# A change to a kernel

A Trainium2 kernel in raw Bass. Each change is traced through the code before it is run; then its result is given, and at the end why.

## The inputs

From the reference program:

~~~python
D_MODEL = 2048
BATCH = 1
SEQ = 256
DEPTH = 1
HEAD_DIM = 128
HEADS = 4
GROUP_W = HEADS * HEAD_DIM
D_MIX = 4 * GROUP_W
N_SOFTMAX_HEADS = 2 * HEADS
MLSTM_CHUNK = 64
MLSTM_CONV = 4
MOBA_BLOCK = 256
MOBA_TOPK = 3
MOBA_QC = 16
RET_CHUNK = 128
NSA_CMP_LEN = 32
NSA_CMP_STRIDE = 16
NSA_SEL_BLOCK = 64
NSA_SEL_TOPN = 4
NSA_WINDOW = 512
NSA_QC = 32
WIN_QBLOCK = 128
N_GROUPS = 4
EXPERTS_PER_GROUP = 8
N_EXPERTS = N_GROUPS * EXPERTS_PER_GROUP
TOP_K_IN_GROUP = 2
D_EXPERT = 512
MOE_BLOCK = 128
NORM_EPS = 1e-6
NEG = -1e30
BIG = 1e9
D_IN = sum(w for _, w in IN_LAYOUT)
kernel_name = 'hybrid_mlstm_moba_retnet_nsa_hmoe'
_drawn_inputs = setup_inputs
def setup_inputs(seed: int = 0) -> dict:
    key = jax.random.key(seed)
    keys = iter(jax.random.split(key, 40))
    def nrm(shape, scale):
        return jax.random.normal(next(keys), shape, jnp.float32) * scale
    L, D, H, DH = DEPTH, D_MODEL, HEADS, HEAD_DIM
    f_bias = jnp.linspace(3.0, 6.0, H, dtype=jnp.float32)[None, :] + nrm((L, H), 0.1)
    return {
        'x': nrm((BATCH, SEQ, D), 1.0),
        'c': nrm((BATCH, D), 1.0),
        'norm1_g': 1.0 + nrm((L, D), 0.02),
        'norm2_g': 1.0 + nrm((L, D), 0.02),
        'ada_w': nrm((L, D, 6 * D), 0.5 * D ** -0.5),
        'ada_b': nrm((L, 6 * D), 0.01),
        'w_in': nrm((L, D, D_IN), D ** -0.5),
        'mlstm_gate_b': jnp.stack([nrm((L, H), 0.1), f_bias], axis=1),
        'mlstm_conv_w': nrm((L, MLSTM_CONV, 2 * GROUP_W), MLSTM_CONV ** -0.5),
        'mlstm_out_g': 1.0 + nrm((L, DH), 0.02),
        'moba_qk_g': 1.0 + nrm((L, 2, DH), 0.02),
        'ret_out_g': 1.0 + nrm((L, DH), 0.02),
        'nsa_q_g': 1.0 + nrm((L, DH), 0.02),
        'nsa_k_g': 1.0 + nrm((L, 3, DH), 0.02),
        'nsa_cmp_pos': nrm((L, 2, NSA_CMP_LEN, DH), 0.02),
        'nsa_cmp_w1': nrm((L, 2, NSA_CMP_LEN * DH, DH), (NSA_CMP_LEN * DH) ** -0.5),
        'nsa_cmp_w2': nrm((L, 2, DH, DH), DH ** -0.5),
        'w_out': nrm((L, D_MIX, D), D_MIX ** -0.5),
        'router_g_w': nrm((L, D, N_GROUPS), D ** -0.5),
        'router_g_b': nrm((L, N_GROUPS), 0.01),
        'router_e_w': nrm((L, D, N_EXPERTS), D ** -0.5),
        'router_e_b': nrm((L, N_EXPERTS), 0.01),
        'exp_w1': nrm((L, N_EXPERTS, D, D_EXPERT), D ** -0.5),
        'exp_w3': nrm((L, N_EXPERTS, D, D_EXPERT), D ** -0.5),
        'exp_w2': nrm((L, N_EXPERTS, D_EXPERT, D), D_EXPERT ** -0.5),
    }
def setup_inputs(seed=0):
    import zlib
    import numpy as np
    out = dict(_drawn_inputs(seed))
    spreads = {}
    factors = {'norm1_g': 7.024,
     'norm2_g': 5.386,
     'ada_b': 5.35,
     'mlstm_out_g': 8.0,
     'moba_qk_g': 8.0,
     'ret_out_g': 8.0,
     'nsa_q_g': 8.0,
     'nsa_k_g': 8.0,
     'nsa_cmp_pos': 8.0,
     'router_g_b': 8.0,
     'router_e_b': 8.0}
    for name, (base, spread) in spreads.items():
        noise = np.random.default_rng([zlib.crc32(name.encode()), seed]).standard_normal(out[name].shape)
        drawn = base * np.exp(spread * noise) if base else spread * noise
        out[name] = jnp.asarray(drawn.astype(out[name].dtype))
    for name, factor in factors.items():
        out[name] = (out[name] * factor).astype(out[name].dtype)
    return out
~~~

## The kernel

This version passes the check below. Parts that the changes do not touch are left out, as marked.

~~~python
from contextlib import ExitStack
import numpy as np
import concourse.bass as bass
from concourse import mybir
F32 = mybir.dt.float32
I32 = mybir.dt.int32
ALU = mybir.AluOpType
ACT = mybir.ActivationFunctionType
AX = mybir.AxisListType.X
P = 128
D = 2048
T = 256
TT = T // P
# ... lines 14 to 17 left out
NE = 32
NG = 4
EPG = NE // NG
# ... lines 21 to 45 left out
N_FIRST = CONST['alibi'][0]
N_EARLY = CONST['decay'][0]
# ... lines 48 to 53 left out
EARLY = ('m_q', 'n_kc', 'n_vc', 'n_q')
# ... lines 55 to 60 left out
ORDER = [('extras', 0), ('sums_31', 'n_ks'), ('sums_24', 'n_ks'), ('blocks', 0), ('gates', 0),
         ('chunk', 'n_ks'), ('corners', 'n_ks'), ('norm', 'n_q'), ('sums_31', 'n_vs'), ('cmp_hid', 0),
         ('sums_24', 'n_vs'), ('turn', 'n_q'),
         ('chunk', 'n_vs'), ('ada', (8, 0)), ('ada', (8, 1)), ('sums_31', 'n_kw'), ('cmp_out', 0), ('sums_24', 'n_kw'),
         ('norm', 'n_ks'), ('cmp_kT', 0),
         ('chunk', 'n_kw'), ('ada', (9, 0)), ('ada', (9, 1)), ('sums_31', 'n_vw'), ('cmp_scores', 0), ('sums_24', 'n_vw'),
         ('turn', 'n_ks'),
         ('chunk', 'n_vw'), ('ada', (10, 0)), ('ada', (10, 1)), ('sums_31', 'm_v'), ('cmp_pT', 0), ('sums_24', 'm_v'),
         ('norm', 'n_kw'), ('cmp_pv', 0),
         ('chunk', 'm_v'), ('ada', (11, 0)), ('ada', (11, 1)), ('corners', 'm_v'), ('ada', (12, 0)), ('scores', 'slc'), ('conv', 'm_q'),
         ('turn', 'n_kw'),
         ('chunk', 'm_k'), ('ada', (12, 1)), ('ada', (13, 0)), ('turn_p', 'slc'), ('sums_31', 'm_o'), ('sums_24', 'm_o'),
         ('pv', 'slc'), ('conv', 'm_k'),
         ('chunk', 'm_o'), ('sums_31', 'b_v'), ('scores', 'win'), ('sums_24', 'b_v'), ('exp', 'win'), ('turn_p', 'win'),
         ('chunk', 'b_v'), ('ada', (13, 1)), ('ada', (14, 0)), ('sums_31', 'r_v'), ('pv', 'win'), ('sums_24', 'r_v'),
         ('m_decay', 0),
         ('chunk', 'r_v'), ('ada', (14, 1)), ('ada', (15, 0)), ('sums_31', 'b_q'), ('turn_y', 'n'), ('sums_24', 'b_q'),
         ('m_scores', 0),
         ('chunk', 'b_q'), ('ada', (15, 1)), ('ada', (16, 0)), ('sums_31', 'b_k'), ('m_pv', 0), ('sums_24', 'b_k'),
         ('norm', 'b_q'), ('m_out', 0), ('early', 'b_k'), ('turn', 'b_q'),
         ('chunk', 'b_k'), ('ada', (16, 1)), ('ada', (17, 0)), ('corners', 'b_k'), ('turn_y', 'm'), ('norm', 'b_k'),
         ('turn', 'b_k'),
         ('chunk', 'r_q'), ('ada', (17, 1)), ('ada', (18, 0)), ('sums_31', 'r_k'), ('ada_sum', 16), ('scores', 'moba'),
         ('ada_sum', 17), ('sums_24', 'r_k'), ('turn_p', 'moba'),
         ('chunk', 'r_k'), ('ada', (18, 1)), ('ada', (19, 0)), ('sums_31', 'r_g'), ('pv', 'moba'), ('sums_24', 'r_g'),
         ('turn', 'r_k'),
         ('chunk', 'r_g'), ('ada', (19, 1)), ('ada', (20, 0)), ('r_scores', 0), ('ada', (20, 1)), ('corners', 'r_g'),
# ... lines 88 to 92 left out
def order_of_pe():
    placed, waiting = [], []
    for step, arg in ORDER:
        if (step, arg) in BETWEEN_HALVES:
            waiting.append((step, arg))
        elif step == 'chunk' and arg in BEHIND_FIVE:
            placed += [('first_half', arg), *waiting, ('to_five', arg), BEHIND_FIVE[arg], ('from_five', arg)]
            waiting = []
        elif step == 'chunk':
            placed += [('first_half', arg), *waiting, ('second_half', arg)]
            waiting = []
        elif step not in ('sums_31', 'sums_24', 'corners', 'early', 'm_out', 'norm', 'exp') and (
                (step, arg) not in BEHIND_FIVE.values()):
# ... lines 106 to 110 left out
CHUNKS = list(EARLY) + [a for s, a in ORDER if s == 'chunk']
# ... lines 112 to 116 left out
def weight_stream():
    items = []
    for n in range(N_PAIRED):
        items += [('ada', n, 0), ('ada', n, 1)]
    for step, arg in ORDER:
        if step == 'ada':
            items.append(('ada', *arg))
        elif step in ('chunk', 'cmp_hid'):
            items += [('cmp' if step == 'cmp_hid' else step, arg, 0), ('cmp' if step == 'cmp_hid' else step, arg, 1)]
    for n in range(D // 512):
        items += [('wout', n, 0), ('wout', n, 1)]
        items += [('ada', *half) for half in ADA_BEHIND.get(n, ())]
    return items
STREAM = weight_stream()
CMP_STEPS = ('hid_summed', 'cmp_projected', 'kc_turned', 'cmp_scores_done', 'cmp_p_turned', 'cmp_pv_done')
RING = 5
HALF = 8 * 512
PER_GROUP = 24
EXPERT_BASE = len(STREAM)
def by_vector(item):
    return item[0] == 'ada'
def halves_used(i):
    v = sum(by_vector(STREAM[j]) for j in range(i))
    return i - v, v
FIRST_FILLS = [len(range(i, EXPERT_BASE, RING)) for i in range(RING)]
SLOT_OF = [*range(10), *range(7), *range(4), 7, 8, 9]
# ... lines 143 to 149 stand in the diff
    "xT_turned2", "diag_ready", "rows_summed", "c_ready", "early_used", "early_turned", "early_full0", "early_full1", "early_full2", "early_full3", "ada_half_used", "g1_copied", "chunk_copied", "h_ready",
    "misc_loaded", "extras_done", "zx_ready", "gates_turned", "gates_read", "blocks_ready",
    "hid_ready", "cmp_steps_done", "kc_normed", "turned_ready", "kct_ready", "sums_ready", "sums_moved",
    "cmp_exp", "cmp_pT_ready", "products_done", "normed", "kc_read", "vc_ready",
    "cmp_scores_read", "scores_read", "m_o_read", "turned", "cmp_y", "o_read", "exp_done",
    "p_turned", "pT_ready", "o_done", "gate_rows_ready", "hsel_ready", "m_cols_turned", "conv_done",
    "m_scores_done", "m_p_ready", "r_p_ready", "m_pv_done",
    "r_pv_done", "m_cols_read", "m_args_ready", "x1_ready", "router_done", "wr_ready", "hid_parts", "corner_copied", "g2_summed", "g2_ready", "part_ready", "first_ready", "counted", "y_ready", "y_turned", "yT_ready", "mask_ready",
    "places_done", "g_ready", "y_added", "gathered", "g_turned", "xt_act", "xt_dve", "gt_ready", "round_shifted", "part_copied",
    "h_turned", "hT_ready", "y_copied", "scattered", "x_loaded0", "x_loaded1", "late_loaded", "c_tanh", "x_squared", "gains_ready",
    "gate_tanh_m", "gate_tanh_r", "n_gate_tanh", "f_abs", "f_exp", "f_one", "f_ln", "gelu_arg", "gelu_tanh",
    "cmp_arg", "cmp_e", "nmax_ready", "conv_sum", "conv_tanh", "enm_ready", "m_decay_ready", "x1_squared", "shift_products", "shift_logits", "shift_read",
    "group_arg", "group_exp", "pair_arg", "pair_exp", "e_ready", "dve_step", "r_o_read",
    "dve_loop_step",
)
def constants():
    c = np.zeros((P, NCONST), np.float32)
    def put(name, a):
        o, w = CONST[name]
        c[:, o:o + w] = np.asarray(a, np.float32).reshape(P, w)
    p = np.arange(P)
    put('ident', np.eye(P))
# ... lines 172 to 190 left out
def build_program(nc, a, out):
    with ExitStack() as ctx:
# ... lines 193 to 196 left out
        ring = [sb(f"ring{s}", HALF) for s in range(RING)]
# ... lines 198 to 226 left out
        W = psum("W", 2048)
        M = psum("M", 1536)
        A = psum("A", 512)
        hT = buf_h[:].rearrange("p (k t) -> p k t", k=KT)
        x1 = buf_h[:].rearrange("p (a d) -> p a d", a=TT)
# ... lines 232 to 288 left out
        pos = sm(TT * (NE + 4))
        gate = sm(TT * (NE + 4))
        rt = sm(40)
        corner = small[:, used[0] - 256:used[0]]
        sem = {name: ctx.enter_context(nc.semaphore(name)) for name in SEMAPHORES}
        slot_full = [sem[f"slot_full{s}"] for s in range(RING)]
        half_used = sem["half_used"]
        def chunk_no(name):
            return CHUNKS.index(name) + 1
        def item_done(eng, kind, arg):
            if arg in EARLY:
                eng.wait_ge(sem["early_used"], KT)
            else:
                eng.wait_ge(half_used, halves_used(STREAM.index((kind, arg, 1)) + 1)[0])
# ... lines 303 to 305 left out
        def halves_of(name):
            return [STREAM.index(('wout', int(name[3:]), hf) if name[:3] == 'out' else ('chunk', name, hf))
                    for hf in range(2)]
        def quarters_of(name):
            a, b = (ring[i % RING] for i in halves_of(name))
# ... lines 311 to 319 left out
        def corners_step(name):
            if ('corners', name) in ORDER:
                return ORDER.index(('corners', name))
            return ORDER.index(('sums_24', CHUNKS[CHUNKS.index(name) + 1]))
        def chunk_psum(name):
            if name[:3] == 'out':
                o = (int(name[3:]) + 1) % 2 * 1024
                return W[:, o:o + 1024]
            if name == 'n_q':
                return M[:, 0:1024]
            o = 1024 * ((CHUNKS.index(name) + 1) % 2)
            return W[:, o:o + 1024]
        def psum_free(name):
            n = CHUNKS.index(name)
# ... lines 334 to 338 left out
        ysb = consts[:, N_FIRST:N_EARLY]
        Gm = tmp[:, 0:256].rearrange("p (a q j) -> p a q j", a=TT, q=4)
        Gg = tmp[:, 256:512].rearrange("p (a q j) -> p a q j", a=TT, q=4)
        GT = tmp[:, 512:768]
# ... lines 343 to 354 left out
        expert_ring = [(Zpad[:, 8192:12288], sem["more_full1"], 0), (PPY[:], sem["more_full2"], 0)]
        expert_ring += [(ring[i % RING][:], slot_full[i % RING], FIRST_FILLS[i % RING])
                        for i in range(EXPERT_BASE - RING, EXPERT_BASE)]
        expert_ring.insert(4, (Zpad[:, 4096:8192], sem["more_full0"], 0))
        expert_ring.append((Zpad[:, 0:4096], sem["more_full3"], 0))
        expert_ring.append((last_slot, sem["more_full4"], 0))
        def expert_arrives(eng, it, j):
            place, full, before = expert_ring[SLOT_OF[j]]
            eng.wait_ge(full, 16 * SLOT_OF.count(SLOT_OF[j]) * it + 16 * (before + SLOT_OF[:j + 1].count(SLOT_OF[j])))
# ... lines 364 to 366 left out
        def load_rounds(eng):
            eng.wait_ge(sem["rounds_ready"], 1)
# ... lines 369 to 371 left out
        def _(sp):
            def early_rows(k):
                if k >= 4:
                    sp.wait_ge(sem["early_used"], k - 3)
                sp.dma_start(early[k % 4], a['early'][k]).then_inc(sem[f"early_full{k % 4}"], 16)
            sp.dma_start(cols[:], a['cols']).then_inc(sem["first_loaded"], 16)
            sp.dma_start(consts[:, 0:2 * P], a['consts'][:, 0:2 * P]).then_inc(sem["first_loaded"], 16)
            for tt in range(TT):
                sp.dma_start(xs[:, tt, :], a['x'][0, tt * P:tt * P + P, :]).then_inc(sem[f"x_loaded{tt}"], 16)
            for i in range(EXPERT_BASE):
                kind, arg, hf = STREAM[i]
                if i >= RING:
                    pe_halves, dve_halves = halves_used(i - RING + 1)
                    if by_vector(STREAM[i - RING]):
                        sp.wait_ge(sem["ada_half_used"], dve_halves)
                    else:
                        sp.wait_ge(half_used, pe_halves)
                sp.dma_start(ring[i % RING][:], a['stream'][i]).then_inc(slot_full[i % RING], 16)
                if kind == 'ada' and arg < N_PAIRED:
                    early_rows(2 * arg + hf)
            def expert_half(g, j):
# ... lines 393 to 397 left out
                sp.dma_start(place, w[4 * g + q, hf]).then_inc(full, 16)
            for j in range(PER_GROUP):
                if j == 0:
                    sp.wait_ge(sem["y_ready"], MIXED.index("r") + 1)
                elif j == 1:
                    sp.wait_ge(sem["y_turned"], MIXED.index("r") + 1)
                elif j == 4:
                    sp.wait_ge(sem["products_done"], products_before('out2') + 5)
                elif 2 <= j < 8:
                    i = EXPERT_BASE - RING + j - (2 if j < 4 else 3)
                    pe_halves, dve_halves = halves_used(i + 1)
                    if by_vector(STREAM[i]):
                        sp.wait_ge(sem["ada_half_used"], dve_halves)
                    else:
                        sp.wait_ge(half_used, pe_halves)
                elif j == 8:
                    sp.wait_ge(sem["router_done"], 1)
                elif j == 9:
                    sp.wait_ge(sem["x1_squared"], 5)
                    sp.wait_ge(sem["g2_summed"], 1)
                elif j >= EXPERT_SLOTS:
                    sp.wait_ge(half_used, PE_BASE + j - halves_since(j) + 1)
                expert_half(0, j)
            rounds = load_rounds(sp)
            with sp.Fori(1, rounds * (NE // 4)) as it:
                for j in range(PER_GROUP):
                    sp.wait_ge(half_used, PER_GROUP * it + (PE_BASE + j - halves_since(j) + 1))
                    expert_half(it % (NE // 4), j)
# ... lines 426 to 432 stand in the diff
        def _(pool):
            pool.memset(minus_half, -0.5).then_inc(sem["exponent_ready"], 1)
            pool.wait_ge(sem["exponent_ready"], 1)
            def rsqrt(v):
                return pool.tensor_tensor(v, v, minus_half[0:v.shape[0], 0:v.shape[1]], ALU.pow)
            pool.wait_ge(sem["x_squared"], 1)
            pool.tensor_scalar(rsx, ssx, 1.0 / D, EPS, ALU.mult, ALU.add).then_inc(sem["x_ms"], 1)
            pool.wait_ge(sem["x_ms"], 1)
            rsqrt(rsx).then_inc(sem["x_rstd"], 1)
            pool.wait_ge(sem["h_ready"], KT)
            pool.dma_start(consts[:, N_FIRST:N_EARLY], a['consts'][:, N_FIRST:N_EARLY]).then_inc(sem["late_loaded"], 16)
            n_att = 0
            for step, arg in ORDER:
                if step == 'cmp_out':
                    pool.wait_ge(sem["kc_ms"], 1)
                    rsqrt(rsc[0:60, :]).then_inc(sem["kc_rstd"], 1)
                elif step == 'norm':
                    pool.wait_ge(sem["norm_ms"], 8 * NORMS.index(arg) + 8)
                    pool.tensor_scalar(rst, ss, 1.0 / DH, EPS, ALU.mult, ALU.add).then_inc(sem["norm_mean"], 1)
                    pool.wait_ge(sem["norm_mean"], NORMS.index(arg) + 1)
                    rsqrt(rst).then_inc(sem["norm_rstd"], 1)
                elif step in ('m_out', 'r_pv'):
                    pool.wait_ge(sem[f"y_{step[0]}_ms"], 1)
                    rsqrt(rsy).then_inc(sem[f"y_{step[0]}_rstd"], 1)
                elif step == 'scores':
                    n_att += 1
                    if arg == 'slc':
                        pool.wait_ge(sem["scores_done"], n_att)
                        o, w = CONST['negmask']
                        pool.dma_start(negmask, a['consts'][:, o:o + w]).then_inc(sem["negmask_loaded"], 16)
                    elif arg == 'win':
                        pool.wait_ge(sem["scores_done"], n_att)
                        o, w = CONST['decay']
                        pool.dma_start(Z[:, 3072:4096], a['consts'][:, o:o + w]).then_inc(sem["decay_loaded"], 16)
                elif step == 'r_scores':
# ... lines 468 to 486 stand in the diff
            def half_arrives():
                i = half[0]
                pe.wait_ge(slot_full[i % RING], 16 * (i // RING + 1))
                return ring[i % RING]
            def half_done(ins):
                ins.then_inc(half_used, 1)
                half[0] += 1
            def turn_x():
                for b in range(4):
                    if b == 0:
                        pe.wait_ge(sem["c_ready"], 4)
                        pe.wait_ge(sem["xhat_ready1"], 2)
                    if b >= 2:
                        pe.wait_ge(sem["xT_copied1"], b - 1)
                    for k in range(4):
                        for tt in range(TT):
                            o = (b % 2) * 1024 + k * T + tt * P
                            ins = pe.transpose(W[:, o:o + P], xs[:, tt, (4 * b + k) * P:(4 * b + k + 1) * P], ident)
                    ins.then_inc(sem["xT_turned1"], 1)
            def c_by_row():
                for b in range(4):
                    pe.wait_ge(sem["diag_ready"], b + 1)
                    pe.matmul(W[:, 512 * b:512 * b + 512], ones, g1b[:, 512 * b:512 * b + 512],
                              start=True, stop=True).then_inc(sem["rows_summed"], 1)
            def g1_by_row(n):
# ... lines 512 to 514 left out
                pe.matmul(A[:], ones, g1_diag[n % 2][:], start=True, stop=True).then_inc(sem["rows_summed"], 1)
            def early_turned(name, k, w, first):
                for h in range(H):
                    if name == 'm_q':
                        dst = M[:, 1024 + h * T:1024 + h * T + T] if h < 2 else A[:, (h - 2) * T:(h - 2) * T + T]
# ... lines 520 to 550 left out
            def seven_products(name, begin, end):
# ... lines 552 to 563 left out
                for i in range(begin, end):
# ... lines 565 to 578 left out
                    elif i == 3:
                        pe.wait_ge(sem["sums_ready"], sums_before(name) + 4)
                        product(r2, S1, w12, False).then_inc(half_used, 1)
# ... lines 582 to 589 left out
                    else:
                        pe.wait_ge(sem["corner_copied"], 5 * s + 4)
                        product(r1, h22, w21, False).then_inc(half_used, 1)
# ... lines 593 to 613 left out
            for step, arg in PE_ORDER:
# ... lines 615 to 733 left out
                elif step == 'pv':
# ... lines 735 to 737 left out
                    for h in range(H):
                        pt = PB[:, h * 384:h * 384 + 384]
                        d = slice(h * DH, h * DH + DH)
# ... lines 741 to 771 left out
                elif step in ('m_pv', 'r_pv'):
# ... lines 773 to 776 left out
                    for h in range(H):
                        d = slice(h * DH, h * DH + DH)
# ... lines 779 to 800 left out
            def turn_x1(n, tiles):
# ... lines 802 to 804 left out
                for k in tiles:
                    for tt in range(TT):
                        o = k % 4 * T + tt * P
                        ins = pe.transpose(M[:, o:o + P], x1[:, tt, k * P:k * P + P], ident)
                ins.then_inc(sem["xT_turned2"], 1)
            def router_wide(n):
# ... lines 811 to 813 left out
                for k in range(4 * n, 4 * n + 4):
                    o = k % 2 * 64
                    ins = pe.matmul(A[o:o + 64, 0:T], wr[:, 64 * k:64 * k + 64], h2T[:, k, :],
# ... lines 817 to 827 left out
            for n in range(D // 512):
                o = (n + 1) % 2 * 1024
                if n < 2:
                    pe.wait_ge(sem["chunk_copied"], len(CHUNKS) - 1 + n)
                else:
                    pe.wait_ge(sem["x1_ready"], n - 1)
                if n == 3:
                    for c in range(2):
                        w = half_arrives()
                        for kk in range(KT):
                            for tt in range(TT):
                                p0 = o + 512 * c + 256 * tt
                                ins = pe.matmul(W[:, p0:p0 + 256], YT[:, kk, tt * P:tt * P + P],
# ... lines 841 to 849 left out
                for hf in range(2 if n == 0 else 0):
# ... lines 851 to 855 left out
                    for k in range(8):
# ... lines 857 to 862 left out
                        for tt in range(TT):
                            kk = 8 * hf + k
                            ins = pe.matmul(W[:, o + tt * 512:o + tt * 512 + 512], YT[:, kk, tt * P:tt * P + P],
# ... lines 866 to 879 left out
            pe.wait_ge(sem["part_ready"], 2)
            pe.wait_ge(sem["shift_read"], 1)
            for tt in range(TT):
                pe.matmul(M[:, 1024 + 64 * tt:1060 + 64 * tt], rpart[:, tt * P:tt * P + P], const('selr')[:, 0:36],
                          start=(tt == 0), stop=False, skip_group_check=True)
            router_by_token(3, range(12, 14))
            router_by_token(4, range(14, 16)).then_inc(sem["router_done"], 1)
            pe.wait_ge(sem["diag_ready"], 9)
            for c in range(4):
                ins = pe.matmul(W[:, 512 * c:512 * c + 512], ones, g2_diag[:, 512 * c:512 * c + 512], start=True, stop=True)
            ins.then_inc(sem["g2_summed"], 1)
            pe.wait_ge(sem["mask_ready"], 1)
            pe.matmul(M[:, 0:2 * NE], tri, mask, start=True, stop=True)
            pe.matmul(M[:, NE:2 * NE], ones, mask[:, 0:NE], start=False, stop=True,
                      skip_group_check=True).then_inc(sem["places_done"], 1)
            pe.matmul(M[:, 512:512 + NE], ones, mask[:, 0:NE], start=True, stop=False)
            pe.matmul(M[:, 512:512 + NE], ones, mask[:, NE:2 * NE], start=False,
                    stop=True).then_inc(sem["counted"], 1)
            def gather(hf):
                for b in range(2 * hf, 2 * hf + 2):
                    for k in range(4 * b, 4 * b + 4):
                        for tt in range(TT):
                            ins = pe.matmul(W[:, k * P:k * P + P], xs[:, tt, k * P:k * P + P],
# ... lines 903 to 917 stand in the diff
                                    start=True, stop=True)
                return ins
            pe.wait_ge(sem["first_ready"], 1)
            pe.wait_ge(sem["xhat_ready2"], 1)
            pe.wait_ge(sem["g2_ready"], 1)
            gather(0)
            rounds = load_rounds(pe)
            with pe.Fori(0, rounds) as r:
                with pe.Fori(0, NE // 4) as g:
                    it = 8 * r + g
# ... lines 928 to 938 stand in the diff
                                pe.wait_ge(sem["xt_act"], 2 * it + (hf + 1))
                                pe.wait_ge(sem["xt_dve"], 2 * it + (hf + 1))
                            w = expert_arrives(pe, it, 6 * q + i)
                            for k in range(8):
                                kk = 8 * hf + k
                                j = k % 4
                                ins = pe.matmul(M[32 * j:32 * j + 32, 512 * w13:512 * w13 + 512],
                                                XT[:, kk, 32 * q:32 * q + 32], w[:, 512 * k:512 * k + 512],
                                                start=(kk < 4), stop=(kk >= KT - 4))
                            ins.then_inc(half_used, 1)
                            if i == (3 if q == 0 else 2):
                                if q == 1:
                                    pe.wait_ge(sem["gt_ready"], it + 2)
                                pe.wait_ge(sem["part_copied"], 8 * it + (2 * q + 1))
                                sum_and_turn(h1T).then_inc(sem["h_turned"], 1)
                        pe.wait_ge(sem["part_copied"], 8 * it + (2 * q + 2))
                        sum_and_turn(h3T).then_inc(sem["h_turned"], 1)
                        pe.wait_ge(sem["hT_ready"], 4 * it + q + 1)
                        pe.wait_ge(sem["y_copied"], 16 * it + 4 * q + 16)
                        for hf in range(2):
                            w = expert_arrives(pe, it, 6 * q + 4 + hf)
                            for c2 in range(2):
                                c = 2 * hf + c2
                                for m in range(4):
                                    ins = pe.matmul(A[32 * m:32 * m + 32, :], hTs[:, 32 * c:32 * c + 32],
# ... lines 964 to 984 stand in the diff
            act.activation(cs[:, 0:16], cols_a[:, CA_C:CA_C + 16], ACT.Tanh, scale=0.5).then_inc(sem["c_tanh"], 1)
            act.wait_ge(sem["x_loaded0"], 16)
            act.activation(tmp[:], xs[:, 0, :], ACT.Square, accum_out=ssx[:, 0:1])
            act.wait_ge(sem["x_loaded1"], 16)
            act.activation(pad[:, 0:D], xs[:, 1, :], ACT.Square, accum_out=ssx[:,
                    1:2]).then_inc(sem["x_squared"], 1)
            act.wait_ge(sem["x_rstd"], 1)
            for tt in range(TT):
                act.activation(xs[:, tt, :], xs[:, tt, :], ACT.Copy, scale=rsx[:, tt:tt + 1]).then_inc(
                    sem["xhat_ready1"], 1)
            for b in range(4):
                act.wait_ge(sem["xT_turned1"], b + 1)
                act.activation(buf_h[:, b * 1024:(b + 1) * 1024], W[:, (b % 2) * 1024:(b % 2) * 1024 + 1024],
                               ACT.Copy).then_inc(sem["xT_copied1"], 1)
            act.dma_start(wx, a['wx']).then_inc(sem["misc_loaded"], 16)
            act.dma_start(w2c, a['w2c']).then_inc(sem["misc_loaded"], 16)
            act.dma_start(consts[:, 2 * P:N_FIRST], a['consts'][:, 2 * P:N_FIRST]).then_inc(sem["misc_loaded"], 16)
            for name in EARLY:
                if name == 'n_q':
                    item_done(act, 'chunk', name)
                else:
                    act.wait_ge(sem["early_turned"], KT)
                if name == 'm_q':
                    act.activation(padv[:, 0, 0:2, 3:T + 3], M[:, 1024:1536].rearrange("p (h t) -> p h t", h=2), ACT.Copy)
                    act.activation(padv[:, 0, 2:4, 3:T + 3], A[:].rearrange("p (h t) -> p h t", h=2),
# ... lines 1010 to 1014 left out
            def copy_corner(name, i):
# ... lines 1016 to 1021 left out
                else:
                    act.wait_ge(half_used, halves_used(halves_of(name)[int(i == 4)] + 1)[0])
# ... lines 1024 to 1028 left out
            for step, arg in ORDER:
# ... lines 1030 to 1055 left out
                elif step == 'chunk' and arg in SEVEN:
# ... lines 1057 to 1075 left out
                elif step == 'chunk':
                    item_done(act, 'chunk', arg)
# ... lines 1078 to 1115 left out
                elif step == 'ada_sum':
# ... lines 1117 to 1119 left out
                    act.activation(g1b[:, 512 * c:512 * c + 512], A[:], ACT.Copy).then_inc(sem["g1_copied"], 1)
# ... lines 1121 to 1155 left out
            def square_sums(n, d):
# ... lines 1157 to 1159 left out
                for tt in range(TT):
                    ins = act.activation(junk[tt][:, 0:d.stop - d.start], x1[:, tt, d], ACT.Square,
# ... lines 1162 to 1169 left out
            square_sums(0, slice(0, 512))
# ... lines 1171 to 1173 left out
            square_sums(1, slice(512, 1024))
# ... lines 1175 to 1177 left out
            square_sums(2, slice(1024, 1536))
            keep_turned(2, 8, 12)
            square_sums(3, slice(1536, 1792))
            keep_turned(3, 12, 14)
            act.wait_ge(sem["part_ready"], 1)
            act.activation(rpart, A[:, 0:T], ACT.Copy).then_inc(sem["part_ready"], 1)
            square_sums(4, slice(1792, 2048))
            keep_turned(4, 14, 16)
            act.wait_ge(sem["x1_rstd"], 1)
            act.activation(xs[:, 0, :], x1[:, 0, :], ACT.Copy, scale=rsx[:, 0:1])
            act.activation(xs[:, 1, :], x1[:, 1, :], ACT.Copy, scale=rsx[:, 1:2]).then_inc(sem["xhat_ready2"], 1)
            act.wait_ge(sem["g2_summed"], 1)
            for m in range(4):
                ins = act.activation(g2c[32 * m:32 * m + 32, :], W[32 * m:32 * m + 32, 512 * m:512 * m + 512], ACT.Copy)
                if m % 2 == 1:
                    ins.then_inc(sem["g2_ready"], 1)
            def dress_tokens(n, hf):
                act.wait_ge(sem["gathered"], 4 * n + (2 * hf + 1))
                for k in range(8 * hf, 8 * hf + 4):
                    ins = act.activation(XT[:, k, :], W[:, k * P:k * P + P], ACT.Identity,
                                         scale=gsc[:, KT + k:KT + k + 1],
                                         bias=modc[:, 3 * KT + k:3 * KT + k + 1])
                ins.then_inc(sem["xt_act"], 1)
# ... lines 1201 to 1205 left out
            rounds = load_rounds(act)
            with act.Fori(0, rounds) as r:
                with act.Fori(0, NE // 4) as g:
                    it = 8 * r + g
                    for q in range(4):
                        if q == 0:
                            dress_tokens(it, 1)
                        act.wait_ge(half_used, PER_GROUP * it + (PE_BASE + 6 * q + (3 if q == 0 else 2)))
                        act.activation(part, M[:, 0:512], ACT.Copy).then_inc(sem["part_copied"], 1)
                        act.wait_ge(sem["h_turned"], 8 * it + (2 * q + 1))
                        if q == 0:
                            act.wait_ge(sem["g_ready"], it + 1)
                        act.activation(ee, h1T, ACT.Tanh, scale=0.5).then_inc(sem["e_ready"], 1)
                        act.wait_ge(half_used, PER_GROUP * it + (PE_BASE + 6 * q + 4))
                        act.activation(part, M[:, 512:1024], ACT.Copy).then_inc(sem["part_copied"], 1)
                        if q == 0:
                            act.wait_ge(sem["g_turned"], it + 1)
                            act.activation(GT, turned_G, ACT.Copy).then_inc(sem["gt_ready"], 1)
                        if q == 3:
                            dress_tokens(it + 1, 0)
        @block.vector
        def _(dve):
# ... lines 1228 to 1231 left out
            def tt_op(o, x, y, op):
                return dve.tensor_tensor(o, x, y, op)
# ... lines 1234 to 1251 left out
            for b in range(4):
                dve.wait_ge(sem["rows_summed"], b + 1)
                dve.tensor_copy(c_rows[:, 512 * b:512 * b + 512], W[:, 512 * b:512 * b + 512]).then_inc(sem["c_ready"], 1)
# ... lines 1255 to 1267 left out
            def ada_half(n, hf):
                i = STREAM.index(('ada', n, hf))
                dve.wait_ge(slot_full[i % RING], 16 * (i // RING + 1))
                to, first = ada_columns(n, hf)
                for j in range(2):
                    w = ring[i % RING][:, D * j:D * j + D]
                    ins = dve.tensor_tensor_reduce(w, w, c_rows[:], 1.0, first[:, j:j + 1], ALU.mult, ALU.add, to[:, j:j + 1])
                ins.then_inc(sem["ada_half_used"], 1)
            def ada_halves_by(n):
                return halves_used(STREAM.index(('ada', n, 1)) + 1)[1]
# ... lines 1278 to 1295 left out
            def sums_31(name):
                s = ALL_SEVEN.index(name)
                w11, w12, w21, w22 = quarters_of(name)
                for i in halves_of(name):
                    dve.wait_ge(slot_full[i % RING], 16 * (i // RING + 1))
# ... lines 1301 to 1372 left out
            for step, arg in ORDER:
                if step == 'sums_31':
                    sums_31(arg)
                elif step == 'sums_24':
                    before = CHUNKS[CHUNKS.index(arg) - 1]
# ... lines 1378 to 1429 left out
                elif step == 'cmp_hid':
                    item_done(dve, 'cmp', 0)
# ... lines 1432 to 1525 left out
                elif step == 'conv':
                    w = int(arg == 'm_k')
                    acc, pd = heads(tslot[arg]), padv[:, w]
                    if w == 0:
                        item_done(dve, 'cmp', 0)
# ... lines 1531 to 1607 left out
            def residual(n, w_ap, d):
                if n > 0:
                    dve.wait_ge(sem["x1_ready"], n)
                else:
                    dve.wait_ge(sem["x_again"], 16)
# ... lines 1613 to 1619 left out
                tt_op(x1[:, :, d], x1[:, :, d], t3, ALU.add).then_inc(sem["x1_ready"], 1)
# ... lines 1621 to 1625 left out
            for n in range(3):
                if n > 0:
                    corners(f'out{n}')
                    residual(n, tmp[:, 0:1024], slice(512 * n, 512 * n + 512))
                if n < 2:
                    sums_24(f'out{n + 1}')
                if n == 0:
                    item_done(dve, 'wout', n)
                    residual(n, W[:, 1024:2048], slice(0, 512))
# ... lines 1635 to 1648 left out
            dve.wait_ge(half_used, halves_used(STREAM.index(('wout', 3, 0)) + 1)[0])
            residual(3, W[:, 0:512], slice(1536, 1792))
            dve.wait_ge(sem["ada_half_used"], halves_used(EXPERT_BASE)[1])
            diagonals(g2_diag, g2_cols).then_inc(sem["diag_ready"], 1)
            item_done(dve, 'wout', 3)
            residual(4, W[:, 512:1024], slice(1792, 2048))
# ... lines 1655 to 1661 left out
            dve.wait_ge(sem["router_done"], 1)
# ... lines 1663 to 1709 left out
            pos3 = pos.rearrange("p (a n) -> p a n", a=TT)
# ... lines 1711 to 1715 left out
            tt_op(pos3[:, :, 0:NE], M[:, 0:2 * NE].rearrange("p (a n) -> p a n", a=TT),
                  mask.rearrange("p (a n) -> p a n", a=TT), ALU.mult).then_inc(sem["dve_step"], 1)
            dve.wait_ge(sem["dve_step"], step_no())
            tt_op(Gm, column(pos3, 0), iob, ALU.is_equal).then_inc(sem["first_ready"], 1)
            dve.wait_ge(sem["counted"], 1)
            dve.tensor_reduce(rt[:, 34:35], M[:, 512:512 + NE], AX, ALU.max).then_inc(sem["dve_step"], 1)
# ... lines 1722 to 1724 left out
            dve.tensor_scalar(cnt_i[:], cnt_i[:], 5, None, ALU.logical_shift_right).then_inc(sem["rounds_ready"], 1)
            def dress_tokens(n, hf):
                dve.wait_ge(sem["gathered"], 4 * n + (2 * hf + 2))
                for k in range(8 * hf + 4, 8 * hf + 8):
                    ins = dve.tensor_scalar(XT[:, k, :], W[:, k * P:k * P + P], gsc[:, KT + k:KT + k + 1],
                                            modc[:, 3 * KT + k:3 * KT + k + 1], ALU.mult, ALU.add)
                ins.then_inc(sem["xt_dve"], 1)
# ... lines 1732 to 1742 left out
            dve.tensor_reduce(rt[:, 16:18], eg, AX, ALU.add).then_inc(sem["dve_step"], 1)
            dve.wait_ge(sem["dve_step"], step_no())
            dve.reciprocal(rt[:, 18:20], rt[:, 16:18]).then_inc(sem["dve_step"], 1)
            dve.wait_ge(sem["dve_step"], step_no())
            dve.wait_ge(sem["pair_exp"], 1)
            dve.tensor_scalar(rt[:, 26:28], rt[:, 24:26], 1.0, None, ALU.add).then_inc(sem["dve_step"], 1)
            dve.wait_ge(sem["dve_step"], step_no())
            dve.reciprocal(rt[:, 28:30], rt[:, 26:28]).then_inc(sem["dve_step"], 1)
            dve.wait_ge(sem["dve_step"], step_no())
            tt_op(rt[:, 30:32], rt[:, 28:30], rt[:, 18:20], ALU.mult).then_inc(sem["dve_step"], 1)
            dve.wait_ge(sem["dve_step"], step_no())
            tt_op(rt[:, 32:34], rt[:, 30:32], rt[:, 24:26], ALU.mult).then_inc(sem["dve_step"], 1)
            dve.wait_ge(sem["dve_step"], step_no())
            tt_op(lev, o1, bc(rt[:, 30:32], EPG), ALU.mult).then_inc(sem["dve_step"], 1)
            dve.wait_ge(sem["dve_step"], step_no())
            tt_op(l2, o2, bc(rt[:, 32:34], EPG), ALU.mult).then_inc(sem["dve_step"], 1)
            dve.wait_ge(sem["dve_step"], step_no())
            tt_op(lev, lev, l2, ALU.add).then_inc(sem["dve_step"], 1)
            dve.wait_ge(sem["dve_step"], step_no())
            tt_op(gate3[:, :, 0:NE].rearrange("p a (g j) -> p a g j", g=NG), ogb, lev.unsqueeze(2).to_broadcast(shp),
                  ALU.mult).then_inc(sem["dve_step"], 1)
            dve.wait_ge(sem["dve_step"], step_no())
# ... lines 1765 to 1775 stand in the diff
            with dve.Fori(0, rounds) as r:
                with dve.Fori(0, NE // 4) as g:
                    it = 8 * r + g
                    count = [0]
                    def loop_step_no():
                        count[0] += 1
                        return LINKS * it + count[0]
                    for q in range(4):
                        if q == 0:
                            dress_tokens(it, 1)
                        dve.wait_ge(sem["e_ready"], 4 * it + q + 1)
                        dve.scalar_tensor_tensor(aa, ee, 1.0, h1T, ALU.add, ALU.mult).then_inc(
                            sem["dve_loop_step"], 1)
                        dve.wait_ge(sem["dve_loop_step"], loop_step_no())
                        dve.wait_ge(sem["h_turned"], 8 * it + (2 * q + 2))
# ... lines 1791 to 1797 stand in the diff
                            tt_op(Gg, Gm, column(gate3, g + 1), ALU.mult).then_inc(sem["g_ready"], 1)
                        elif q == 3:
                            dress_tokens(it + 1, 0)
                        dve.wait_ge(half_used, PER_GROUP * it + (PE_BASE + 6 * q + 6))
# ... lines 1802 to 1816 stand in the diff
    return np.asarray(w).reshape(n, P, -1).transpose(1, 0, 2).reshape(P, -1)
def stream_half(inputs, kind, arg, hf):
    rows = slice(1024 * hf, 1024 * hf + 1024)
    if kind == 'ada':
        o = 512 * ADA_LATER[arg - N_PAIRED] + 256 * hf if arg >= N_PAIRED else P * (2 * arg + hf)
        starts = (o, o + P) if arg >= N_PAIRED else (D + o, o)
        return np.concatenate([np.asarray(inputs['ada_w'][0, :, b:b + P]).T for b in starts], 1)
    if kind == 'chunk' and arg in SEVEN:
        w = np.asarray(inputs['w_in'][0, rows, COL[arg]:COL[arg] + GW])
        return np.concatenate([rows_by_partition(w[:, 256 * c:256 * c + 256], 8) for c in range(2)], 1)
    if kind == 'chunk':
        return rows_by_partition(inputs['w_in'][0, rows, COL[arg]:COL[arg] + GW], 8)
    if kind == 'cmp':
        return rows_by_partition(inputs['nsa_cmp_w1'][0, hf], CMP_LEN)
    w = np.concatenate([inputs['w_out'][0, GW * i:GW * i + GW, 512 * arg:512 * arg + 512]
                        for i in (('m', 'b', 'r', 'n').index(m) for m in MIX_Y)], 0)
    if arg in (1, 2):
        return np.concatenate([rows_by_partition(w[rows, 256 * c:256 * c + 256], 8) for c in range(2)], 1)
    if arg == 3:
        return rows_by_partition(w[:, 256 * hf:256 * hf + 256], KT)
    return rows_by_partition(w[rows], 8)
def early_rows_of(inputs, k):
    return np.concatenate([inputs['w_in'][0, P * k:P * k + P, COL[c]:COL[c] + GW] for c in EARLY], 1)
# ... lines 1840 to 1851 left out
def packed_experts(w):
    w = np.asarray(w)[0].reshape(NE, 2, -1, P, w.shape[-1])
    return np.ascontiguousarray(w.transpose(0, 1, 3, 2, 4)).reshape(NE, 2, P, HALF)
def kernel(**inputs):
# ... lines 1856 to 1873 left out
    arrays["in_stream"] = np.stack([stream_half(inputs, *half) for half in STREAM])
# ... lines 1875 to 1880 left out
~~~

## The check

Each version is built for the chip and then run in the instruction-level simulator with its race detector on. The run must end, and the outputs must be finite and agree with the reference within bounds. A version can fail by a data race, a semaphore race, a deadlock, NaN or inf, wrong values, a read of memory that it has not written, or a refusal by the build. The simulator fills memory that was never written with NaN and refuses most reads of bytes that still belong to an earlier tile.

## Change 1, to the kernel above

~~~diff
--- before.py
+++ after.py
@@ -143,7 +143,7 @@
 EXPERT_SLOTS = 10
 PE_BASE = halves_used(EXPERT_BASE)[0]
 SEMAPHORES = (
-    "slot_full0", "slot_full1", "slot_full2", "slot_full3", "slot_full4", "more_full0", "more_full1", "more_full2", "more_full3", "more_full4", "half_used", "rounds_ready", "out_ready", "stored",
+    "slot_full0", "slot_full1", "slot_full2", "slot_full3", "slot_full4", "more_full0", "more_full1", "more_full2", "more_full3", "more_full4", "half_used", "rounds_ready", "stored",
     "exponent_ready", "x_ms", "x_rstd", "kc_ms", "kc_rstd", "norm_ms", "norm_mean", "norm_rstd", "y_m_ms", "y_r_ms", "y_m_rstd", "y_r_rstd", "scores_done", "negmask_loaded",
     "decay_loaded", "r_scores_done", "router_loaded", "x_again", "x1_ms", "x1_rstd",
     "first_loaded", "xhat_ready1", "xhat_ready2", "xT_copied1", "xT_copied2", "xT_turned1",
@@ -426,7 +426,7 @@
             by_token = out[0].rearrange("(a p) d -> p a d", p=P)
             for b in range(4):
                 d = slice(512 * b, 512 * b + 512)
-                sp.wait_ge(sem["out_ready"], 2 * b + 2)
+                sp.wait_ge(sem["y_added"], 64 * rounds + (2 * b + 2))
                 sp.dma_start(by_token[:, :, d], x1[:, :, d]).then_inc(sem["stored"], 16)
             sp.wait_ge(sem["stored"], 64)
         @block.gpsimd
@@ -468,19 +468,16 @@
                     pool.wait_ge(sem["r_scores_done"], 1)
                     pool.dma_start(wr, a['wr']).then_inc(sem["router_loaded"], 16)
                     pool.dma_start(rb[:], a['rb'].to_broadcast([P, 36])).then_inc(sem["router_loaded"], 16)
-                elif (step, arg) == ('chunk', CHUNKS[-1]):
-                    item_done(pool, 'chunk', arg)
-                    i = STREAM.index(('wout', 1, 1))
-                    pool.wait_ge(slot_full[i % RING], 16 * (i // RING + 1))
-                    pool.dma_start(x1, a['x'][0].rearrange("(a p) d -> p a d", p=P)).then_inc(sem["x_again"], 16)
+            item_done(pool, 'chunk', CHUNKS[-1])
+            i = STREAM.index(('wout', 1, 1))
+            pool.wait_ge(slot_full[i % RING], 16 * (i // RING + 1))
+            pool.dma_start(x1, a['x'][0].rearrange("(a p) d -> p a d", p=P)).then_inc(sem["x_again"], 16)
             pool.wait_ge(sem["x1_ms"], 1)
             rsqrt(rsx).then_inc(sem["x1_rstd"], 1)
             pool.memset(GT, 0.0).then_inc(sem["gt_ready"], 1)
             pool.wait_ge(sem["gt_ready"], 1)
-            pool.wait_ge(sem["g_ready"], 1)
-            for q in range(4):
-                pool.memset(ysb[32 * q:32 * q + 32, :], 0.0).then_inc(sem["y_copied"], 4)
-                pool.wait_ge(sem["y_copied"], 4 * q + 4)
+            pool.wait_ge(sem["router_done"], 1)
+            pool.memset(ysb[:, 0:64], 0.0).then_inc(sem["y_copied"], 16)
         @block.tensor
         def _(pe):
             half = [0]
@@ -903,15 +900,13 @@
                                             tmp[:, 128 * tt:128 * tt + 128], start=(tt == 0), stop=(tt == 1))
                     ins.then_inc(sem["gathered"], 1)
             def scatter(n):
-                pe.wait_ge(sem["gt_ready"], n + 1)
-                pe.wait_ge(sem["y_copied"], 16 * n + 16)
-                for tt in range(TT):
-                    if tt == 1:
-                        pe.wait_ge(sem["y_added"], 2 * n + 1)
-                    for b in range(4):
-                        ins = pe.matmul(W[:, 512 * b:512 * b + 512], GT[:, tt * P:tt * P + P],
-                                        ysb[:, 512 * b:512 * b + 512], start=True, stop=True)
-                    ins.then_inc(sem["scattered"], 1)
+                pe.wait_ge(sem["gt_ready"], n + 2)
+                for b in range(4):
+                    pe.wait_ge(sem["y_copied"], 16 * n + (29 + b))
+                    pe.matmul(W[:, 512 * b:512 * b + 512], GT[:, 0:P], ysb[:, 512 * b:512 * b + 512],
+                              start=True, stop=True).then_inc(sem["scattered"], 1)
+                    pe.matmul(M[:, 512 * b:512 * b + 512] if b < 3 else A[:], GT[:, P:2 * P],
+                              ysb[:, 512 * b:512 * b + 512], start=True, stop=True).then_inc(sem["scattered"], 1)
             def sum_and_turn(dst):
                 for c in range(4):
                     ins = pe.matmul(dst[:, 32 * c:32 * c + 32], part[:, P * c:P * c + P], const('sel'),
@@ -928,11 +923,14 @@
                     for q in range(4):
                         if q == 3:
                             pe.wait_ge(sem["g_ready"], it + 2)
-                            pe.wait_ge(sem["y_added"], 2 * it + 2)
+                            pe.wait_ge(sem["y_added"], 8 * it + 8)
                             gather(0)
                         for i in range(4):
                             w13, hf = (i % 2, i // 2) if q == 0 else (i // 2, i % 2)
+                            if (q, i) in ((0, 0), (0, 1)):
+                                pe.wait_ge(sem["y_added"], 8 * it + (2 * i + 2))
                             if (q, i) == (0, 2):
+                                pe.wait_ge(sem["y_added"], 8 * it + 8)
                                 pe.wait_ge(sem["g2_ready"], 2)
                                 gather(1)
                             if q == 0 and w13 == 0:
@@ -964,21 +962,14 @@
                                                     w[:, 2048 * c2 + 512 * m:2048 * c2 + 512 * m + 512],
                                                     start=(c == 0), stop=(c == 3))
                             ins.then_inc(half_used, 1)
-                        if q == 0:
+                        if q == 3:
                             scatter(it)
+                        elif q == 0:
                             pe.wait_ge(sem["g_ready"], it + 1)
                             for tt in range(TT):
                                 ins = pe.transpose(turned_G[:, tt * P:tt * P + P],
                                                    tmp[:, 256 + 128 * tt:384 + 128 * tt], ident)
                             ins.then_inc(sem["g_turned"], 1)
-            pe.wait_ge(sem["xt_act"], 16 * rounds + 1)
-            pe.wait_ge(sem["xt_dve"], 16 * rounds + 1)
-            for b in range(4):
-                pe.wait_ge(sem["y_copied"], 128 * rounds + (13 + b))
-                pe.matmul(W[:, 512 * b:512 * b + 512], GT[:, 0:P], ysb[:, 512 * b:512 * b + 512],
-                          start=True, stop=True).then_inc(sem["scattered"], 1)
-                pe.matmul(M[:, 512 * b:512 * b + 512] if b < 3 else A[:], GT[:, P:2 * P],
-                          ysb[:, 512 * b:512 * b + 512], start=True, stop=True).then_inc(sem["scattered"], 1)
         @block.scalar
         def _(act):
             act.wait_ge(sem["first_loaded"], 32)
@@ -1765,11 +1756,14 @@
             dve.wait_ge(sem["first_ready"], 1)
             tt_op(Gg, Gm, column(gate3, 0), ALU.mult).then_inc(sem["g_ready"], 1)
             dve.tensor_copy(gate3[:, :, NE:NE + 4], gate3[:, :, 0:4])
-            dve.tensor_scalar(pos3[:, :, NE:NE + 4], pos3[:, :, 0:4], -32.0, None, ALU.add)
+            dve.tensor_scalar(pos3[:, :, NE:NE + 4], pos3[:, :, 0:4], -32.0, None, ALU.add).then_inc(sem["y_added"], 8)
             def add_scattered(n):
-                for tt in range(TT):
-                    dve.wait_ge(sem["scattered"], 2 * n + tt + 1)
-                    tt_op(x1[:, tt, :], W[:], x1[:, tt, :], ALU.add).then_inc(sem["y_added"], 1)
+                for b in range(4):
+                    d = slice(512 * b, 512 * b + 512)
+                    dve.wait_ge(sem["scattered"], 8 * n + (2 * b + 1))
+                    tt_op(x1[:, 0, d], W[:, d], x1[:, 0, d], ALU.add).then_inc(sem["y_added"], 1)
+                    dve.wait_ge(sem["scattered"], 8 * n + (2 * b + 2))
+                    tt_op(x1[:, 1, d], M[:, d] if b < 3 else A[:], x1[:, 1, d], ALU.add).then_inc(sem["y_added"], 1)
             rounds = load_rounds(dve)
             dve.wait_ge(sem["g2_ready"], 2)
             LINKS = 1 + 4
@@ -1791,7 +1785,6 @@
                         dve.scalar_tensor_tensor(hTs, h3T, 0.5, aa, ALU.mult, ALU.mult).then_inc(
                             sem["hT_ready"], 1)
                         if q == 0:
-                            add_scattered(it)
                             dve.wait_ge(sem["g_turned"], it + 1)
                             tt_op(Gm, column(pos3, g + 1), iob, ALU.is_equal).then_inc(sem["dve_loop_step"], 1)
                             dve.wait_ge(sem["dve_loop_step"], loop_step_no())
@@ -1802,15 +1795,11 @@
                         for m in range(4):
                             tt_op(ysb[32 * q:32 * q + 32, 512 * m:512 * m + 512], A[32 * m:32 * m + 32, :],
                                   g2c[32 * m:32 * m + 32, :], ALU.mult).then_inc(sem["y_copied"], 1)
+                        if q == 3:
+                            add_scattered(it)
                     assert count[0] == LINKS
                 dve.tensor_scalar(pos, pos, -32.0, None, ALU.add).then_inc(sem["round_shifted"], 1)
                 dve.wait_ge(sem["round_shifted"], r + 1)
-            for b in range(4):
-                d = slice(512 * b, 512 * b + 512)
-                dve.wait_ge(sem["scattered"], 16 * rounds + (2 * b + 1))
-                tt_op(x1[:, 0, d], W[:, d], x1[:, 0, d], ALU.add).then_inc(sem["out_ready"], 1)
-                dve.wait_ge(sem["scattered"], 16 * rounds + (2 * b + 2))
-                tt_op(x1[:, 1, d], M[:, d] if b < 3 else A[:], x1[:, 1, d], ALU.add).then_inc(sem["out_ready"], 1)
 AS_GIVEN = ('x',)
 EXPERTS = ('exp_w1', 'exp_w3', 'exp_w2')
 def rows_by_partition(w, n):
~~~

### Trace

1. The diff, hunk by hunk:
   - Semaphore `out_ready` is removed.
   - SP's final stores now wait on `y_added` at `64 * rounds + (2 * b + 2)`.
   - Pool: the `x1` reload moves from inside the ORDER loop to after it. The `ysb` clear becomes one memset of 64 columns that adds 16 to `y_copied`, gated by `router_done`.
   - PE `scatter(n)`: eight matmuls into W banks 0-3, M banks 0-2 and A, with `gt_ready` at n + 2, `y_copied` per block, and one `scattered` increment each.
   - PE loop: new `y_added` waits at q = 0. `gather(0)`'s wait becomes 8it + 8.
   - PE: `scatter(it)` moves from q = 0 to q = 3. The tail after the loop, with its `xt_act` and `xt_dve` waits, goes.
   - DVE: `y_added` starts at 8. `add_scattered` works by column block and moves to the end of q = 3. The tail adds go.

2. SP's count. The `pos3` tensor_scalar gives 8, and each trip gives 8 more (four blocks, two adds). A round has NE // 4 = 8 trips, so the end value is 8 + 64 * rounds. The last trip's block b ends at 64 * rounds + 2b + 2, which is the value waited for. At rounds = 1, b = 0, that is 66: the last trip starts from 64 and its two adds of block 0 reach it. `x1[:, :, d]` is then final for that block.

3. Pool's reload. Does moving it behind the later steps make a circle? It now follows the router loads (`r_scores_done`) and `rsqrt(rsy)` (`y_r_ms`). Its consumer is `residual(0)`, which waits for `x_again` and stands after DVE's ORDER loop. The waits the DMA itself had, `item_done(pool, 'chunk', CHUNKS[-1])` and the slot wait, stay with it. The producers of `y_r_ms` are in lines left out. No printed line makes a circle.

4. The `ysb` clear. Is any row of `ysb` read unwritten, with only columns 0:64 cleared? The old first scatter at q = 0 of trip 0 read it before any product. The new first reader is `scatter(0)`, behind `y_copied` 29 to 32. DVE writes `ysb[32 * q:32 * q + 32, 512 * m:...]` for q = 0..3 and m = 0..3, all 128 rows and 2048 columns, before then. The 16 of the memset also pass PE's `16 * it + 4 * q + 16` at q = 0, and DVE's first write follows that product through `half_used`, so the memset is ordered before it.

5. `y_copied` in `scatter`. After trip n's q = 2 the count is 16 + 16n + 12 = 16n + 28. q = 3's m = b brings 16n + 29 + b. For n = 0 these are 29, 30, 31, 32; for n = 7 they are 141 to 144. Block b of all four quarters is complete at that point, since DVE counts in its own queue order.

6. `gt_ready`. Pool's memset gives 1, ACT's copy of `turned_G` in trip n gives n + 2, and `scatter(n)` waits for n + 2. ACT overwrites GT for the next trip only after `g_turned` at it + 2, which PE raises after `scatter(it)`, so the GT read is ordered.

7. The banks at the next trip's q = 0. (0, 0) writes M bank 0 behind `8 * it + 2`, (0, 1) writes M bank 1 behind `8 * it + 4`. At it = 1 these are 10 and 12; `add_scattered(0)` goes from 8 to 16, and 10 and 12 are the ends of blocks 0 and 1. `gather(1)`, writing W banks 2 and 3, waits for 16. The first `sum_and_turn` and the first write of A in the trip come after that wait. At it = 0 the initial 8 opens all of them. These reuses close.

8. `scattered`. Eight increments a trip, one per matmul in the order W block, M or A block; DVE waits 8n + 2b + 1 and 8n + 2b + 2. At n = 0, b = 3: 7 and 8. Matches.

9. Now the W banks at the time of the moved scatter. At the start of q = 3 PE runs `gather(0)` for the next group: `for b in range(2 * hf, 2 * hf + 2)` with hf = 0 and `W[:, k * P:k * P + P]` for k = 0..7, columns 0 to 1023, banks 0 and 1. Its readers are the two `dress_tokens(it + 1, 0)`: ACT takes k = 0..3 (W columns 0:512, bank 0), DVE takes k = 4..7 (512:1024, bank 1). `scatter(it)`, at the end of the same q = 3, writes W[:, 0:512] first. Is each reader finished by then?

10. DVE's reader: in q = 3 DVE runs `dress_tokens(it + 1, 0)` and then the `half_used` wait and the four `ysb` writes. The last of its dressing instructions is in front of them in DVE's queue, which the Trainium skill's PSUM page calls strict FIFO, and the `y_copied` 16n + 29 awaited by PE follows. Bank 1 has an ordering.

11. ACT's reader: in q = 3 ACT copies `part` (`part_copied`), runs Tanh (`e_ready`), copies `part` again (`part_copied` to 8it + 8), and only then runs `dress_tokens(it + 1, 0)`, whose one increment is `xt_act` to 2it + 3. Which PE wait before `scatter(it)` covers that? `part_copied` at 8it + 8 is raised before the dressing. `hT_ready` and `y_copied` come from DVE, which waits on `e_ready`, `h_turned`, `gathered` and `half_used`, none raised by or after ACT's dressing. `gt_ready` n + 2 dates from q = 0. `xt_act` at 2it + 3 is awaited by PE only as `2 * it + (hf + 1)` of the next trip's q = 0, after the scatter. The old code scattered behind those q = 0 waits, and its tail opened with `xt_act` at `16 * rounds + 1`; that tail wait is among the removed lines.

12. Checked with numbers, it = 0: ACT reads W bank 0 for k = 0..3 after `gathered` reaches 5, and raises `xt_act` to 3. PE's matmul into W[:, 0:512] needs `gt_ready` 2 and `y_copied` 29, neither of which follows `xt_act` 3. The two accesses to the same bytes are unordered on every trip, the last included. If PE is early, XT for the next group takes scattered sums. The time between them is probably enough for ACT's four short activations, so values may well come out right, but the ordering is missing. The Trainium skill's PSUM page states that TensorE writing a bank and quadrant that ScalarE reads at once is a collision error and not arbitrated.

13. The remaining places: M bank 2's h1T is read by ACT before `e_ready`, and h1T and M bank 0's h3T by DVE before `hT_ready`, both ahead of the scatter; A is read by DVE's `ysb` writes, and A's scatter is behind `y_copied` 16n + 32. M banks 0 and 1 are behind `part_copied`. These close.

14. Forecast: counters balance and no circle appears, so no hang and no unwritten read is expected. The one fault is the PE write of W bank 0 in `scatter(it)` against ACT's `dress_tokens(it + 1, 0)` read, unordered on every schedule in the first trip. The race detector should report it before any output is compared.

Verdict before the run: it fails with a data race (chance of passing: 4 in 100).

### Result

The version failed with a data race.

~~~text
PsumBankConflict: PSUM bank conflict (core 0): PE WRITE(W) and the earlier Activation READ(W) both use PSUM bank 0, partitions 0-31, and nothing orders them: the earlier instruction is Activation instruction #275 and engine PE is only synchronized with Activation instructions through #271.
Prior Instruction I-3509 : ACT Activation out=[dt.float32@g1b_set+384:[[2048, 128], [1, 128]]] in=[dt.float32@W_set+384:[[2048, 128], [1, 128]], dt.float32@modc_set+51:[[64, 128], [1, 1]], dt.float32@gsc_set+19:[[32, 128], [1, 1]], 0] func=ActivationFunctionType.Identity  update:S[xt_act]++1
Current Instruction I-2924 :  PE Matmult wait:S[y_copied]>=R[PE_tmp_2921] out=[dt.float32@W_set:[[2048, 128], [1, 512]]] in=[dt.float32@consts_set+752:[[2800, 128], [1, 512]], dt.float32@tail_set+512:[[6452, 128], [1, 128]]] start_tensor_calc=True stop_tensor_calc=True tile_size=(128, 128) tile_position=(0, 0)  update:S[scattered]++1
~~~

## Trying a fix

Steps 9 to 12 found this fault. Activation #275, reading `W_set+384` and raising `xt_act`, is the k = 3 dressing; PE, ordered only through #271, writes bank 0 behind `y_copied`. A repair must order `scatter(n)` behind `xt_act` at 2n + 3, the order that the removed tail wait supplied.

~~~diff
--- before.py
+++ after.py
@@ -902,4 +902,5 @@
             def scatter(n):
                 pe.wait_ge(sem["gt_ready"], n + 2)
+                pe.wait_ge(sem["xt_act"], 2 * n + 3)
                 for b in range(4):
                     pe.wait_ge(sem["y_copied"], 16 * n + (29 + b))
~~~

`xt_act` is 1 before the loop and reaches 2n + 3 only after the four dressings in trip n's q = 3. Those need `gathered` 4n + 5 and earlier PE products, all issued before `scatter(n)`, so no circle forms. Bank 1 is already covered by DVE's queue order and `y_copied`. The remaining risk is a second fault hidden by this one, such as the earlier clear of `ysb` or a reuse of M or A in trip 1; the printed waits cover these. Chance of passing: 88 in 100.

The patched version passed the check.

The run confirms that the wait for `xt_act` at 2n + 3 cures the fault; the patched version was not run on a chip. The wait stands in front of the first matmul, which is the one that writes bank 0. The cause's "the order that the removed tail wait supplied" holds for the last trip; earlier trips had the q = 0 waits. The forecast's "the printed waits cover these" partly guesses: other readers of the columns under `ysb` are left out.

## Why change 1 failed

Rule: the PSUM page says that TensorE and ScalarE on one bank and quadrant at once is an error that the hardware does not arbitrate, so a chip whose timing overlaps them is harmed too. Before the change the scatter stood in q = 0, behind that trip's `xt_act` and `xt_dve` waits, and the tail after the loop had its own pair for the last group.

The trace in hindsight. Step 11 decided it: it listed what PE awaits before the scatter and found nothing raised after ACT's dressing. Steps 9, 10 and 12 hold too; the patched version adds no wait for bank 1 and passes. Step 3 rested on left-out lines for `y_r_ms`; the patched version, which keeps that move, settles that no circle arises in the simulator. That pass also settles there the `ysb` clear of 64 columns (step 4) and the bank reuses of steps 7 and 13. Step 12's remark that values may well come out right is a guess: not run.

To carry over. When a PSUM write is moved, list every other engine that reads or writes the same bank and quadrant. For each access that should come before the write, find a chain of waits that starts from an increment given by that access or by a later compute instruction or drain of its engine; an increment that the engine gave before the access does not count. For each access that should come after, find the chain that starts at the write.
